# A change to a kernel

A Trainium2 kernel in Tile for eight cores. Each change is traced through the code before it is run; then its result is given, and at the end why.

## The inputs

From the reference program:

~~~python
D_MODEL = 1024
BATCH = 1
SEQ = 256
DEPTH = 2
D_MIX = D_MODEL
LRU_WIDTH = D_MIX // 2
LRU_BLOCKS = 8
LRU_BLOCK_W = LRU_WIDTH // LRU_BLOCKS
LRU_C = 8.0
CONV_WIDTH = 4
CONV_PAD = (CONV_WIDTH // 2, CONV_WIDTH - 1 - CONV_WIDTH // 2)
N_HEADS = 8
N_KV_HEADS = 2
KV_GROUP = N_HEADS // N_KV_HEADS
HEAD_DIM = (D_MIX - LRU_WIDTH) // N_HEADS
ATT_WIDTH = N_HEADS * HEAD_DIM
KV_WIDTH = N_KV_HEADS * HEAD_DIM
WINDOW = 128
BLOCK = 128
N_BUCKETS = 32
MAX_DISTANCE = 128
D_FF = ((8 * D_MODEL // 3 + 255) // 256) * 256
FFN_RES = 0.5
EPS = 1e-6
NEG_INF = -1e30
D_IN = 2 * LRU_WIDTH + ATT_WIDTH + 2 * KV_WIDTH
SPLITS = (LRU_WIDTH, 2 * LRU_WIDTH, 2 * LRU_WIDTH + ATT_WIDTH, 2 * LRU_WIDTH + ATT_WIDTH + KV_WIDTH)
kernel_name = 'hymba_style_rglru_swa_macaron_encoder'
~~~

The reference program's inputs, by name, type and shape, before any split over the cores:

~~~text
x: bfloat16 [1, 256, 1024]
ffn1_norm: bfloat16 [2, 1024]
ffn1_w_gate: bfloat16 [2, 1024, 2816]
ffn1_w_up: bfloat16 [2, 1024, 2816]
ffn1_w_down: bfloat16 [2, 2816, 1024]
mix_norm: bfloat16 [2, 1024]
w_in: bfloat16 [2, 1024, 1792]
conv_w: bfloat16 [2, 4, 512]
conv_b: bfloat16 [2, 512]
lru_w_a: bfloat16 [2, 2, 8, 64, 64]
lru_b_a: bfloat16 [2, 2, 512]
lru_w_x: bfloat16 [2, 2, 8, 64, 64]
lru_b_x: bfloat16 [2, 2, 512]
lru_lambda: bfloat16 [2, 2, 512]
attn_sink: bfloat16 [2, 8]
rel_bias: bfloat16 [32, 8]
lru_out_norm: bfloat16 [2, 512]
attn_out_norm: bfloat16 [2, 512]
w_out: bfloat16 [2, 1024, 1024]
ffn2_norm: bfloat16 [2, 1024]
ffn2_w_gate: bfloat16 [2, 1024, 2816]
ffn2_w_up: bfloat16 [2, 1024, 2816]
ffn2_w_down: bfloat16 [2, 2816, 1024]
final_norm: bfloat16 [1024]
~~~

## The kernel

This version passes the check below.

~~~python
import math
import numpy as np
import ml_dtypes
from concourse import mybir, bass
AF = mybir.ActivationFunctionType
OP = mybir.AluOpType
BF = mybir.dt.bfloat16
F32 = mybir.dt.float32
AXX = mybir.AxisListType.X
ET = mybir.EngineType
CORES = ("core_a", "core_b", "hbm")
EPS = 1e-6
NEG = -1e30
def input_shard_spec():
    last2 = (None, CORES)
    last3 = (None, None, CORES)
    return {
        "ffn1_w_gate": last3, "ffn1_w_up": last3, "ffn1_w_down": last3,
        "ffn2_w_gate": last3, "ffn2_w_up": last3, "ffn2_w_down": last3,
        "w_out": last3,
        "mix_norm": last2, "ffn2_norm": last2, "final_norm": (CORES,),
        "conv_w": last3, "conv_b": last2,
        "lru_w_a": (None, None, CORES, None, None), "lru_w_x": (None, None, CORES, None, None),
        "lru_b_a": last3, "lru_b_x": last3, "lru_lambda": last3,
        "attn_sink": last2, "rel_bias": last2,
    }
def bias_table():
    d = np.arange(512) - 255
    n = np.abs(d)
    nf = np.maximum(n, 1).astype(np.float32)
    large = 8 + (np.log(nf / np.float32(8)) / np.float32(math.log(16)) * np.float32(8)).astype(np.int32)
    large = np.minimum(large, 15)
    bucket = (d > 0).astype(np.int32) * 16 + np.where(n < 8, n, large)
    tab = np.zeros((33, 512), np.float32)
    ok = n <= 128
    tab[bucket[ok], np.arange(512)[ok]] = 1.0
    tab[32, ~ok] = NEG
    return tab.astype(ml_dtypes.bfloat16)
def kernel(tc, ins, outs):
    nc = tc.nc
    out = outs[0]
    GROUPS = [list(range(8))]
    V, S, P, T = nc.vector, nc.scalar, nc.gpsimd, nc.tensor
    tab_dram = nc.inline_tensor(bias_table(), name="bias_tab")
    skew = nc.dram_tensor("skew_scratch", [128, 512], BF)
    pid = nc.sync.partition_id()
    pcol = nc.sync.snap(pid * 64)
    kcol = nc.sync.snap((pid // 4) * 64)
    fcol = nc.sync.snap(pid * 128)
    with tc.sbuf_pool(name="const", bufs=1) as cp, tc.sbuf_pool(name="tmp", bufs=2) as tp, \
            tc.sbuf_pool(name="mix", bufs=1) as mp, \
            tc.psum_pool(name="psg", bufs=4) as pg4, \
            tc.psum_pool(name="psq", bufs=2) as pq2, tc.psum_pool(name="psd", bufs=2) as pd2, \
            tc.manual_schedule(engines={ET.PE, ET.Activation, ET.DVE, ET.Pool, ET.SP}):
        def ps(pool, dt=F32):
            return pool.tile([128, 512] if dt == F32 else [128, 1024], dt, name="ps", tag="ps")
        def ctile(shape, dt, name):
            return cp.tile(shape, dt, name=name)
        xd = {e: [ctile([128, 8, 128], BF, f"xd{e}_{n}") for n in range(2)] for e in (1, 2, 3, 4, 5, 6)}
        sd = {e: [ctile([128, 8, 1], F32, f"sd{e}_{n}") for n in range(2)] for e in (1, 2, 3, 4, 5, 6)}
        hd = {f: [ctile([128 if c < 2 else 96, 8, 128], BF, f"hd{f}_{n}_{c}") for n in range(2) for c in range(3)] for f in range(2)}
        yd = [ctile([128, 8, 256], BF, f"yd{l}") for l in range(2)]
        ysd = [ctile([128, 8, 4], F32, f"ysd{l}") for l in range(2)]
        shared = [t[:] for d in (xd, sd, hd) for v in d.values() for t in v] + [t[:] for t in yd + ysd]
        def dep(a, b):
            tc.add_manual_dep(a.ins, b.ins.name, mybir.DependencyInfo(mybir.DependencyClass.Sync, mybir.DependencyReason.DATA), reason="load window")
        def load(dst, src, after=None, eng=None):
            d = (eng or nc.sync).dma_start(out=dst, in_=src)
            if after is not None:
                dep(d, after)
        xf = ctile([128, 2, 1024], BF, "xf")
        g0row = ctile([8, 128], BF, "g0row")
        lamr = ctile([2, 128], BF, "lamr")
        rows = ctile([15, 128], BF, "rows")
        goro = ctile([16, 128], BF, "goro")
        brow = ctile([1, 2, 128], BF, "brow")
        mg = ctile([65, 2, 2, 5, 128], BF, "mg")
        frow = ctile([1, 128], BF, "frow")
        srow = ctile([1, 2], BF, "srow")
        rb = ctile([33, 1], BF, "rb")
        tab = ctile([33, 512], BF, "tab")
        wab = ctile([64, 2, 2, 128], BF, "wab")
        xo = ctile([128, 2, 128], BF, "xo")
        xin = ins["x"][0].rearrange("(n p) d -> p n d", p=128)
        V.memset(rows[:], 0.0)
        load(xf[:, 0, :], xin[:, 0, :])
        load(xf[:, 1, :], xin[:, 1, :])
        load(g0row[:], ins["ffn1_norm"][0].rearrange("(k p) -> k p", p=128))
        load(lamr[:].rearrange("l (d c) -> l d c", d=2), ins["lru_lambda"][:, :, :])
        small = [(rows[0:2, :], ins["mix_norm"][:, :]), (rows[2:4, :], ins["ffn2_norm"][:, :]),
                 (goro[:, 0:64], ins["attn_out_norm"].rearrange("l (r c) -> (l r) c", c=64)),
                 (goro[:, 64:128], ins["lru_out_norm"].rearrange("l (r c) -> (l r) c", c=64)),
                 (rows[5:6, 0:64], ins["conv_b"][0:1, :]), (rows[10:11, 0:64], ins["conv_b"][1:2, :]),
                 (rows[6:10, 0:64], ins["conv_w"][0]), (rows[11:15, 0:64], ins["conv_w"][1]),
                 (rb[0:32, :], ins["rel_bias"][:, :])]
        small2 = [(brow[:, :, 0:64], ins["conv_b"].rearrange("(o l) c -> o l c", o=1)),
                  (brow[:, :, 64:128], ins["conv_b"].rearrange("(o l) c -> o l c", o=1)),
                  (mg[64:65, :, 0, 0, :].rearrange("o l (d c) -> o l d c", d=2), ins["lru_b_a"].rearrange("(o l) d c -> o l d c", o=1)),
                  (mg[64:65, :, 1, 0, :].rearrange("o l (d c) -> o l d c", d=2), ins["lru_b_x"].rearrange("(o l) d c -> o l d c", o=1)),
                  (frow[:], ins["final_norm"].rearrange("(o f) -> o f", o=1)),
                  (srow[:], ins["attn_sink"].rearrange("l o -> o l"))]
        wgu, wd0, wd1 = {}, {}, {}
        for f in range(4):
            wgu[f] = ctile([128, 8, 2, 352], BF, f"wgu{f}")
            wd0[f] = ctile([128, 8, 256], BF, f"wd0{f}")
            wd1[f] = ctile([96, 8, 128], BF, f"wd1{f}")
        FN = [("ffn1", 0), ("ffn2", 0), ("ffn1", 1), ("ffn2", 1)]
        def load_gu1(f, k0, k1, j, after=None):
            pre, l = FN[f]
            nm = ("_w_gate", "_w_up")[j]
            load(wgu[f][:, k0:k1, j, :], ins[pre + nm][l].rearrange("(k p) f -> p k f", p=128)[:, k0:k1, :], after)
        def load_gu(f, k0, k1, after=None):
            for j in range(2):
                load_gu1(f, k0, k1, j, after)
        def load_d1(f, i, after=None):
            pre, l = FN[f]
            d = ins[pre + "_w_down"][l].rearrange("(r i) f -> r i f", r=8)
            r0 = i % 2 * 4
            if i < 2:
                load(wd0[f][:, r0:r0 + 4], d[r0:r0 + 4, 0:256, :].rearrange("r (p m) f -> p r (m f)", m=2), after)
            else:
                load(wd1[f][:, r0:r0 + 4], d[r0:r0 + 4, 256:352, :].rearrange("r p f -> p r f"), after)
        win = {l: ctile([128, 8, 5, 64], BF, f"win{l}") for l in range(2)}
        wo = {l: ctile([128, 8, 128], BF, f"wo{l}") for l in range(2)}
        def load_win(l, js, after=None):
            w = ins["w_in"][l]
            a = w[:, 0:1536].rearrange("(k p) (j c) -> p k j c", p=128, c=512)
            b = w[:, 1536:1792].rearrange("(k p) (j c) -> p k j c", p=128, c=128)
            for j in js:
                src = a[:, :, j, bass.ds(pcol, 64)] if j < 3 else b[:, :, j - 3, bass.ds(kcol, 64)]
                load(win[l][:, :, j, :], src, after)
        def load_wo(l, after=None):
            o = ins["w_out"][l]
            load(wo[l][64:128], o[0:512, :].rearrange("(r p) f -> p r f", p=64), after)
            load(wo[l][0:64], o[512:1024, :].rearrange("(r p) f -> p r f", p=64), after)
        load_gu(0, 0, 2)
        load_gu(0, 2, 5)
        load_gu(0, 5, 8)
        for i in range(4):
            load_d1(0, i)
        load(tab[:], tab_dram[:, :])
        load(xo[:], xin[:, :, bass.ds(fcol, 128)])
        load(rows[4:5, :], ins["ffn1_norm"][1:2, bass.ds(fcol, 128)])
        load(wab[:, 0].rearrange("c l (d j) -> c l d j", d=2), ins["lru_w_a"].rearrange("l d o c j -> (o c) l d j"))
        load(wab[:, 1].rearrange("c l (d j) -> c l d j", d=2), ins["lru_w_x"].rearrange("l d o c j -> (o c) l d j"))
        load_win(0, range(3))
        wrm = ctile([128, 512], BF, "wrm")
        V.memset(wrm[:], 0.0)
        ident_f = ctile([128, 128], F32, "ident_f")
        P.memset(ident_f[:], 0.0)
        P.affine_select(out=ident_f[:], in_=ident_f[:], compare_op=OP.not_equal, fill=1.0, base=0,
                        pattern=[[-1, 128]], channel_multiplier=1)
        ident = ctile([128, 128], BF, "ident")
        V.tensor_copy(ident[:], ident_f[:])
        ones_b = ctile([65, 256], BF, "ones_b")
        V.memset(ones_b[:], 1.0)
        one_c = ctile([128, 1], BF, "one_c")
        V.memset(one_c[:], 1.0)
        nhalf = ctile([128, 2], F32, "nhalf")
        V.memset(nhalf[:], -0.5)
        selF = ctile([128, 128], BF, "selF")
        selR = ctile([128, 128], BF, "selR")
        P.memset(selF[:], 0.0)
        P.memset(selR[:], 0.0)
        P.tensor_scalar(out=selF[0:64, 64:128], in0=ident[0:64, 0:64], scalar1=0.5, scalar2=1.0, op0=OP.mult, op1=OP.mult)
        P.tensor_scalar(out=selR[64:128, 64:128], in0=ident[64:128, 64:128], scalar1=0.5, scalar2=1.0, op0=OP.mult, op1=OP.mult)
        P.memset(rb[32:33, :], 1.0)
        xp = ctile([64, 259], BF, "xp")
        P.memset(xp[:], 0.0)
        for a in small + small2[:4]:
            load(*a, eng=nc.gpsimd)
        dact = ctile([1, 2], F32, "dact")
        V.memset(dact[:], 0.5)
        def preload(func):
            S.activation(out=dact[:, 1:2], in_=dact[:, 0:1], func=func)
        preload(AF.Exp)
        def warm(k, pool=None):
            pw = ps(pool or pq2)
            for i in range(k):
                T.matmul(pw[:], lhsT=wrm[:, 0:128], rhs=wrm[:], start=True, stop=True)
        warm(7)
        s_half = ctile([128, 2], F32, "s_half")
        s_neg = ctile([128, 2], F32, "s_neg")
        pgt = ps(pd2, BF)
        T.transpose(pgt[:, 8:10], lamr[:], ident[0:2, 0:2])
        T.transpose(pgt[:, 0:8], g0row[:], ident[0:8, 0:8])
        gl0 = ctile([128, 10], F32, "gl0")
        V.tensor_copy(gl0[:], pgt[:, 0:10])
        lam = gl0[:, 8:10]
        al = ctile([128, 2], F32, "al")
        ml = ctile([128, 2], F32, "ml")
        V.tensor_scalar(out=ml[:], in0=lam, scalar1=-1.0, scalar2=0.0, op0=OP.mult, op1=OP.max)
        V.scalar_tensor_tensor(out=al[:], in0=ml[:], scalar=2.0, in1=lam, op0=OP.mult, op1=OP.add)
        el = ctile([128, 2], F32, "el")
        S.activation(out=el[:], in_=al[:], func=AF.Exp, scale=-1.0)
        xT0 = ctile([128, 8, 2, 128], BF, "xT0")
        def xt0(k):
            px = ps(pd2 if k % 2 else pq2, BF)
            for n in range(2):
                T.transpose(px[:, n * 128:(n + 1) * 128], xf[:, n, k * 128:(k + 1) * 128], ident[:])
            src = px[:, 0:256].rearrange("p (n t) -> p n t", n=2)
            if k in (5, 7):
                S.activation(out=xT0[:, k], in_=src, func=AF.Copy, scale=gl0[:, k:k + 1])
            else:
                V.tensor_scalar(out=xT0[:, k], in0=src, scalar1=gl0[:, k:k + 1], scalar2=None, op0=OP.mult)
        rstd = {}
        def make_rstd(e, n, v):
            r = ctile([128, 1], F32, f"rstd{e}_{n}")
            P.tensor_tensor(out=r[:], in0=v[:], in1=nhalf[:, 0:1], op=OP.pow)
            rstd[e, n] = r
        junk, junk2 = (ctile([128, 1024], BF, f"junk{i}") for i in range(2))
        ss0 = [ctile([128, 1], F32, f"ss0{n}") for n in range(2)]
        def first_rstd():
            V.scalar_tensor_tensor(out=junk2[:], in0=xf[:, 1, :], scalar=1.0, in1=xf[:, 1, :], op0=OP.mult, op1=OP.mult, accum_out=ss0[1][:])
            for n in range(2):
                v = tp.tile([128, 1], F32, name="v")
                V.tensor_scalar(out=v[:], in0=ss0[n][:], scalar1=1.0 / 1024, scalar2=EPS, op0=OP.mult, op1=OP.add)
                make_rstd(0, n, v)
        col = ctile([128, 15], F32, "col")
        hg = ctile([128, 5], F32, "hg")
        gco = ctile([128, 16], BF, "gco")
        epsc = ctile([128, 1], F32, "epsc")
        V.memset(epsc[:], EPS)
        cdiag = ctile([64, 2, 4, 64], BF, "cdiag")
        gfin = ctile([128, 128], F32, "gfin")
        bias = ctile([128, 2, 258], BF, "bias")
        sinkc = ctile([128, 2], F32, "sinkc")
        GI = {1: 0, 2: 2, 3: 4, 4: 1, 5: 3}
        xres, xg = [None, None], [None, None]
        pcs = []
        def cols_mm():
            pc = ps(pd2, BF)
            pcs.append(pc)
            T.transpose(pc[:, 0:15], rows[:], ident[0:15, 0:15])
            T.transpose(pc[:, 272:288], goro[:], ident[0:16, 0:16])
            for n in range(2):
                T.transpose(pc[:, 16 + n * 128:144 + n * 128], xo[:, n, :], ident[:])
        def setup_cols():
            pc = pcs[0]
            V.tensor_copy(col[:], pc[:, 0:15])
            V.tensor_scalar(out=hg[:], in0=col[:, 0:5], scalar1=0.5, scalar2=None, op0=OP.mult)
            V.tensor_copy(gco[:], pc[:, 272:288])
            px = pc[:, 16:272]
            for n in range(2):
                xres[n] = tp.tile([128, 128], F32, name=f"xr{n}")
                V.tensor_copy(xres[n][:], px[:, n * 128:(n + 1) * 128])
        def taps(out, mat, c, n, eng):
            w = out.shape[-1]
            eng.tensor_tensor(out=out, in0=mat.unsqueeze(1).to_broadcast([64, n, w]), in1=col[0:64, c:c + n].unsqueeze(2).to_broadcast([64, n, w]), op=OP.mult)
        def setup_conv(l):
            taps(cdiag[:, l], ident[0:64, 0:64], 6 + 5 * l, 4, P)
            taps(mg[0:64, l, 0], wab[:, 0, l, :], 5 + 5 * l, 5, P)
        def setup_conv2(l, eng):
            taps(mg[0:64, l, 1], wab[:, 1, l, :], 5 + 5 * l, 5, eng)
        rbb = ctile([33, 128], BF, "rbb")
        bv = ctile([128, 512], BF, "bv")
        pbs = []
        def bias_row():
            V.tensor_copy(rbb[:], rb[:, 0:1].to_broadcast([33, 128]))
        def bias_mm():
            pb = ps(pd2)
            pbs.append(pb)
            T.matmul(pb[:], lhsT=rbb[:], rhs=tab[:], start=True, stop=True)
        def bias_out():
            S.activation(out=bv[:], in_=pbs[0][:], func=AF.Copy)
        def bias_skew(after):
            load(skew[:, :], bv[:], after)
            load(bias[:, :, 0:256], bass.AP(skew[:, :].tensor, 255, [[511, 128], [-128, 2], [1, 256]]))
        def set_sink(l):
            V.tensor_copy(bias[:, :, 256:257], sinkc[:, l:l + 1].to_broadcast([128, 2]).unsqueeze(2))
        def setup_rows():
            pb = ps(pq2)
            T.matmul(pb[:, 0:128], lhsT=ones_b[0:1, 0:128], rhs=frow[:], start=True, stop=True)
            T.matmul(pb[:, 128:130], lhsT=ones_b[0:1, 0:128], rhs=srow[:], start=True, stop=True)
            V.tensor_copy(gfin[:], pb[:, 0:128])
            V.tensor_copy(sinkc[:], pb[:, 128:130])
            set_sink(0)
        with tc.collective(replica_groups=GROUPS, shared_outs=shared, sems=64) as cc:
            used = [0]
            pend, late = [], []
            def flush():
                while pend:
                    pend.pop(0)()
            def bcast(dst, src, pat):
                i = used[0]
                used[0] += 1
                cc.remote_dma_broadcast_einops(dst, src, remote_sem=cc.sems[i], repeat=pat)
                cc.wait_inc(cc.sems[i], 16, acquire=[dst])
            def rr(e, n):
                if e == 0:
                    return
                v = tp.tile([128, 1], F32, name="v")
                jk = tp.tile([128, 8], F32, name="jk")
                V.tensor_scalar(out=jk[:], in0=sd[e][n][:, :, 0], scalar1=1.0 / 1024, scalar2=EPS,
                                op0=OP.mult, op1=OP.add, accum_out=v[:])
                make_rstd(e, n, v)
            pub, hooks = {}, {}
            def set_xg(e, n):
                if e in GI:
                    xg[n] = tp.tile([128, 128], F32, name=f"xg{n}")
                    P.tensor_scalar(out=xg[n][:], in0=xres[n][:], scalar1=col[:, GI[e]:GI[e] + 1], scalar2=1.0, op0=OP.mult, op1=OP.mult)
            def publish(e, n, p, half):
                xs = tp.tile([128, 128], BF, name="xs")
                g = (hg if half else col)[:, GI[e]:GI[e] + 1]
                xn = tp.tile([128, 128], F32, name=f"xr{n}")
                def total():
                    V.scalar_tensor_tensor(out=xn[:], in0=p, scalar=0.5 if half else 1.0, in1=xres[n][:], op0=OP.mult, op1=OP.add)
                    xres[n] = xn
                first = False
                if first:
                    total()
                pub[e, n] = V.scalar_tensor_tensor(out=xs[:], in0=p, scalar=g, in1=xg[n][:], op0=OP.mult, op1=OP.add)
                bcast(xd[e][n][:], xs[:], "R p t -> S p R t")
                if not first:
                    total()
                sq = tp.tile([128, 128], BF, name="sqx")
                S.activation(out=sq[:], in_=xn[:], func=AF.Square)
                def rest():
                    pss = ps(pq2)
                    T.matmul(pss[:, 0:1], lhsT=sq[:], rhs=one_c[:], start=True, stop=True)
                    ssc = tp.tile([128, 1], F32, name="ssc")
                    c = V.tensor_copy(ssc[:], pss[:, 0:1])
                    if (e, n) in hooks:
                        hooks[e, n](c)
                    bcast(sd[e][n][:], ssc[:].rearrange("p (o f) -> p o f", o=1)[:, 0, :], "R p f -> S p R f")
                    set_xg(e + 1, n)
                return rest
            def publish_final(n, p):
                xn = tp.tile([128, 128], F32, name=f"xr{n}")
                V.scalar_tensor_tensor(out=xn[:], in0=p, scalar=0.5, in1=xtok[n][:], op0=OP.mult, op1=OP.add)
                ssc = tp.tile([128, 1], F32, name="ssc")
                jq = tp.tile([128, 128], BF, name="jq")
                S.activation(out=jq[:], in_=xn[:], func=AF.Square, accum_out=ssc[:])
                xs = tp.tile([128, 128], BF, name="xs")
                V.tensor_tensor(out=xs[:], in0=xn[:], in1=gfin[:], op=OP.mult)
                bcast(sd[6][n][:], ssc[:].rearrange("p (o f) -> p o f", o=1)[:, 0, :], "R p f -> S p R f")
                bcast(xd[6][n][:], xs[:], "R p t -> S p R t")
            xtok = {}
            def make_xtok():
                for n in range(2):
                    pt = ps(pq2)
                    T.transpose(pt[:, 0:128], xres[n][:], ident_f[:])
                    xtok[n] = ctile([128, 128], F32, f"xtok{n}")
                    S.activation(out=xtok[n][:], in_=pt[:, 0:128], func=AF.Copy)
            def xT(e, n, k):
                return xT0[:, k, n, :] if e == 0 else xd[e][n][:, k, :]
            def ffn(f, e, early=None, last=None, gap=None):
                w = wgu[f]
                tokmaj = f == 3
                pm, hh = {}, {}
                WD = (128, 128, 96)
                def reg(n, c):
                    if e > 0:
                        return pm[n, c][:, 0:2 * WD[c]]
                    p = pm[n, c % 2]
                    return p[:, 0:256] if c < 2 else p[:, 256:448]
                def mm(n, c, k):
                    rhs = w[:, k, :, 256:352] if c == 2 else w[:, k, :, c:256:2]
                    T.matmul(reg(n, c), lhsT=xT(e, n, k), rhs=rhs, start=(k == 0 and e > 0), stop=(k == 7), skip_group_check=(e == 0))
                def ev(n, c):
                    r = rstd[e, n][:]
                    W = WD[c]
                    s = tp.tile([128, W], BF, name=f"s{c}")
                    hh[n, c] = tp.tile([128, W], BF, name=f"h{c}")
                    p = reg(n, c)
                    S.activation(out=s[:], in_=p[:, 0:W], func=AF.Silu, scale=r)
                    V.scalar_tensor_tensor(out=hh[n, c][:], in0=p[:, W:2 * W], scalar=r, in1=s[:], op0=OP.mult, op1=OP.mult)
                def tr(n, c):
                    W = 128 if c < 2 else 96
                    q = ps(pq2, BF)
                    T.transpose(q[0:W, 0:128], hh[n, c][:], ident[:])
                    hs = tp.tile([W, 128], BF, name=f"hs{c}")
                    i = V.tensor_copy(hs[:], q[0:W, 0:128])
                    bcast(hd[f % 2][n * 3 + c][:], hs[:], "R p t -> S p R t")
                    return i
                pdn = {}
                def dn(n, c, r0=0, r1=8):
                    for R in range(r0, r1):
                        a, b = hd[f % 2][n * 3 + c][:, R, :], wd1[f][:, R, :] if c == 2 else wd0[f][:, R, c * 128:(c + 1) * 128]
                        if not tokmaj:
                            a, b = b, a
                        T.matmul(pdn[n][:, 0:128], lhsT=a, rhs=b, start=(c == 0 and R == 0), stop=(c == 2 and R == 7))
                def fin(n):
                    if tokmaj:
                        publish_final(n, pdn[n][:, 0:128])
                        return None
                    return publish(e + 1, n, pdn[n][:, 0:128], True)
                rr(e, 0)
                for n in range(2):
                    for b in range(3 if e > 0 else 2):
                        pm[n, b] = ps(pd2 if b == 2 else pg4)
                if e == 0:
                    for b in pm.values():
                        T.matmul(b[:], lhsT=wrm[:, 0:128], rhs=wrm[:], start=True, stop=False, skip_group_check=True)
                    S.activation(out=junk[:], in_=xf[:, 0, :], func=AF.Square, accum_out=ss0[0][:])
                    preload(AF.Silu)
                    def mmk(n, k):
                        for c in range(3):
                            mm(n, c, k)
                    xt0(0)
                    xt0(1)
                    xt0(2)
                    for n, k, x in ((0, 0, 3), (0, 1, 4), (1, 0, 5), (1, 1, 6), (0, 2, 7)):
                        mmk(n, k)
                        xt0(x)
                    first_rstd()
                    bias_row()
                    for n, k in ((0, 3), (0, 4), (1, 2), (1, 3), (0, 5), (0, 6), (0, 7)):
                        mmk(n, k)
                    for a in small2[4:]:
                        load(*a, eng=nc.gpsimd)
                    for c in range(3):
                        ev(0, c)
                    for k in (4, 5, 6, 7):
                        for c in range(3):
                            mm(1, c, k)
                        if k > 4:
                            tr(0, k - 5)
                    ev(1, 0)
                    warm(2)
                    ev(1, 1)
                    tr(1, 0)
                    ev(1, 2)
                    bias_mm()
                    load_win(0, (3,), tr(1, 1))
                    bias_out()
                    cols_mm()
                    tr(1, 2)
                    setup_cols()
                    pdn[0], pdn[1] = ps(pd2), ps(pg4)
                    dn(0, 0)
                    setup_rows()
                    for n in range(2):
                        set_xg(1, n)
                    setup_conv(0)
                    dn(0, 1)
                    dn(0, 2)
                else:
                    for c in range(3):
                        for k in range(8):
                            mm(0, c, k)
                            if k == 7 and c == 0:
                                flush()
                            if k == 4 and c == 2:
                                tr(0, 0)
                        ev(0, c)
                        if c == 1:
                            rr(e, 1)
                            if f == 1:
                                while late:
                                    late.pop()()
                    for c in range(3):
                        for k in range(8):
                            mm(1, c, k)
                            if c == 0 and k in (1, 5):
                                i = tr(0, 1 + k // 5)
                                if gap and k == 5:
                                    gap(i)
                            if c == 2 and k == 1:
                                tr(1, 0)
                        ev(1, c)
                    pdn[0], pdn[1] = ps(pg4), ps(pg4)
                    dn(0, 0, 0, 3)
                    tr(1, 1)
                    dn(0, 0, 3, 8)
                    dn(0, 1, 0, 5)
                    tr(1, 2)
                    dn(0, 1, 5, 8)
                    dn(0, 2)
                if tokmaj:
                    make_xtok()
                if f == 0:
                    S.activation(out=el[:], in_=el[:], func=AF.Ln, bias=1.0)
                    V.scalar_tensor_tensor(out=s_half[:], in0=ml[:], scalar=1.0, in1=el[:], op0=OP.mult, op1=OP.add)
                    V.tensor_scalar(out=s_neg[:], in0=s_half[:], scalar1=4.0, scalar2=None, op0=OP.mult)
                    V.tensor_scalar(out=s_half[:], in0=s_half[:], scalar1=-4.0, scalar2=None, op0=OP.mult)
                if f in (0, 2):
                    preload(AF.Exp)
                r = fin(0)
                if early:
                    early()
                dn(1, 0)
                dn(1, 1)
                if r:
                    r()
                dn(1, 2)
                if tokmaj:
                    rr(6, 0)
                r = fin(1)
                if last:
                    last()
                if r:
                    pend.append(r)
                if e == 0:
                    pend.append(lambda: setup_conv2(0, V))
                    late.append(lambda: (setup_conv(1), setup_conv2(1, P)))
            def mixer(l, e, after_y):
                w = win[l]
                gs = slice(64, 128)
                t12, prt, t3 = [ps(pg4), ps(pg4)], ps(pg4), ps(pg4)
                pr = prt[:, 0:256]
                pcv, pax, pxx = ps(pd2), ps(pd2), t3
                G = mp.tile([128, 128], F32, name="G")
                g2 = mp.tile([128, 128], F32, name="g2")
                gt = mp.tile([128, 128], F32, name="gt")
                gp = (gs, slice(0, 64))
                GC = math.sqrt(2.0 / math.pi)
                qs = mp.tile([64, 256], BF, name="qs")
                ks = mp.tile([64, 256], BF, name="ks")
                vs = mp.tile([128, 2, 64], BF, name="vs")
                pl = []
                def conv(n, p=None, j=None):
                    p = pcv if p is None else p
                    lo, hi = ((0, 126), (126, 256))[n]
                    for i in range(4):
                        mv = xp[:, lo + i:hi + i]
                        f, r = (cdiag[:, l, i, :], cdiag[:, l, i, :]) if j is None else (mg[0:64, l, j, i + 1, 0:64], mg[0:64, l, j, i + 1, 64:128])
                        T.matmul(p[0:64, lo:hi], lhsT=f, rhs=mv, start=False, stop=(i == 3), skip_group_check=True)
                        T.matmul(p[64:128, 256 - hi:256 - lo], lhsT=r, rhs=mv[:, ::-1], start=False, stop=(i == 3), skip_group_check=True)
                def gate_bias(j):
                    p = (pax, pxx)[j]
                    T.matmul(p[:, 0:256], lhsT=mg[:, l, j, 0, :], rhs=ones_b[:], start=True, stop=False, skip_group_check=True)
                T.matmul(pcv[:, 0:256], lhsT=brow[:, l, :], rhs=ones_b[0:1, :], start=True, stop=False, skip_group_check=True)
                rr(e, 0)
                for n in range(2):
                    h = slice(n * 128, (n + 1) * 128)
                    for k in range(8):
                        T.matmul(t12[n][:, 0:128], lhsT=w[:, k, 0:2, :], rhs=xT(e, n, k), start=(k == 0), stop=(k == 7))
                    for k in range(8):
                        if n == 0 and k == 5:
                            flush()
                        T.matmul(t12[n][:, 128:256], lhsT=w[:, k, 2:4, :], rhs=xT(e, n, k), start=(k == 0), stop=(k == 7))
                    if n == 0:
                        gate_bias(0)
                    else:
                        cs = mp.tile([128, 256], F32, name="cs")
                        S.activation(out=cs[:], in_=t12[1][:, 0:256], func=AF.Copy)
                        conv(0, pax, 0)
                    T.matmul(pr[:, h], lhsT=rstd[e, n][:, 0:1].to_broadcast([128, 128]), rhs=ident_f[:], start=True, stop=True)
                    if n:
                        R, cc_ = pr[:, h], cs
                        gate_bias(1)
                        conv(0, pxx, 1)
                    else:
                        cc_ = t12[n]
                        R = mp.tile([128, 128], F32, name="prs")
                        S.activation(out=R[:], in_=pr[:, h], func=AF.Copy)
                        rr(e, 1)
                    q = cc_[:, 128:256]
                    V.tensor_tensor(out=xp[:, 2 + n * 128:130 + n * 128], in0=cc_[0:64, 0:128], in1=R[0:64], op=OP.mult)
                    V.scalar_tensor_tensor(out=qs[:, h], in0=q[0:64], scalar=0.125, in1=R[0:64], op0=OP.mult, op1=OP.mult)
                    V.tensor_tensor(out=ks[:, h], in0=q[64:128], in1=R[64:128], op=OP.mult)
                    V.tensor_tensor(out=G[gp[n]], in0=cc_[gs, 0:128], in1=R[gs], op=OP.mult)
                P.tensor_tensor(out=g2[:], in0=G[:], in1=G[:], op=OP.mult)
                P.tensor_scalar(out=g2[:], in0=g2[:], scalar1=0.044715, scalar2=1.0, op0=OP.mult, op1=OP.add)
                P.tensor_tensor(out=g2[:], in0=g2[:], in1=G[:], op=OP.mult)
                conv(1, pax, 0)
                conv(1, pxx, 1)
                for m in range(2):
                    p = ps(pq2)
                    T.matmul(p[:, 0:257], lhsT=ident[:], rhs=bias[:, m, 0:257], start=True, stop=False, skip_group_check=True)
                    T.matmul(p[:, 0:256], lhsT=qs[:, m * 128:(m + 1) * 128], rhs=ks[:], start=False, stop=True, skip_group_check=True)
                    pl.append(p)
                warm(2, pg4)
                conv(0)
                conv(1)
                t3 = ps(pg4)
                for n in range(2):
                    for k in range(8):
                        T.matmul(t3[:, n * 64:(n + 1) * 64], lhsT=xT(e, n, k), rhs=w[:, k, 4, :], start=(k == 0), stop=(k == 7))
                warm(2, pg4)
                ng, pe, rs = {}, {}, {}
                def neg(n):
                    ng[n] = mp.tile([128, 1], F32, name=f"ng{n}")
                    V.tensor_reduce(out=ng[n][:], in_=pl[n][:, 0:257], axis=AXX, op=OP.max, negate=True)
                for n in range(2):
                    pe[n] = mp.tile([128, 258], BF, name=f"pe{n}")
                    rs[n] = mp.tile([128, 1], F32, name=f"rs{n}")
                def softexp(n):
                    S.activation(out=pe[n][:, 0:257], in_=pl[n][:, 0:257], func=AF.Exp, bias=ng[n][:], accum_out=rs[n][:])
                Tr = mp.tile([128, 256], F32, name="Tr")
                S.activation(out=Tr[:], in_=pax[:, 0:256], func=AF.Tanh, scale=0.5)
                L = mp.tile([128, 256], F32, name="L")
                V.tensor_scalar(out=L[:], in0=Tr[:], scalar1=1.0, scalar2=s_half[:, l:l + 1], op0=OP.add, op1=OP.mult)
                Ti = mp.tile([128, 256], F32, name="Ti")
                S.activation(out=Ti[:], in_=pxx[:, 0:256], func=AF.Tanh, scale=0.5)
                neg(0)
                neg(1)
                th = mp.tile([128, 256], F32, name="th")
                S.activation(out=th[:], in_=Tr[:], func=AF.Tanh, scale=s_neg[:, l:l + 1], bias=s_neg[:, l:l + 1])
                av = mp.tile([128, 256], F32, name="av")
                S.activation(out=av[:], in_=L[:], func=AF.Exp)
                softexp(0)
                S.activation(out=gt[:], in_=g2[:], func=AF.Tanh, scale=GC)
                softexp(1)
                a2 = mp.tile([128, 256], F32, name="a2")
                V.tensor_tensor(out=a2[:], in0=av[:], in1=av[:], op=OP.mult)
                m = mp.tile([128, 256], F32, name="m")
                V.scalar_tensor_tensor(out=m[:], in0=a2[:], scalar=1.0, in1=th[:], op0=OP.add, op1=OP.mult)
                P.tensor_tensor(out=wo[l][:], in0=wo[l][:], in1=gco[:, l * 8:l * 8 + 8].unsqueeze(2).to_broadcast([128, 8, 128]), op=OP.mult)
                sq = mp.tile([128, 256], BF, name="sq")
                S.activation(out=sq[:], in_=m[:], func=AF.Sqrt, scale=0.25)
                ptp = [ps(pg4, BF) for _ in range(2)]
                for n in range(2):
                    V.reciprocal(rs[n][:], rs[n][:])
                    pn = mp.tile([128, 256], BF, name=f"pn{n}")
                    V.tensor_scalar(out=pn[:], in0=pe[n][:, 0:256], scalar1=rs[n][:], scalar2=None, op0=OP.mult)
                    for kt in range(2):
                        T.transpose(ptp[kt][:, n * 128:n * 128 + 128], pn[:, kt * 128:(kt + 1) * 128], ident[:])
                wv = mp.tile([128, 256], BF, name="wv")
                V.scalar_tensor_tensor(out=wv[:], in0=Ti[:], scalar=1.0, in1=pcv[:, 0:256], op0=OP.add, op1=OP.mult)
                warm(1)
                V.tensor_copy(vs[:].rearrange("p n c -> p (n c)"), t3[:, 0:128])
                pT = [mp.tile([128, 256], BF, name=f"pT{kt}") for kt in range(2)]
                V.tensor_scalar(out=pT[0][:], in0=ptp[0][:, 0:256], scalar1=rstd[e, 0][:], scalar2=None, op0=OP.mult)
                S.activation(out=pT[1][:], in_=ptp[1][:, 0:256], func=AF.Copy, scale=rstd[e, 1][:])
                pat = ps(pg4)
                for kt in range(2):
                    T.matmul(pat[0:64, 0:256], lhsT=vs[:, kt, :], rhs=pT[kt][:], start=(kt == 0), stop=(kt == 1))
                uv = mp.tile([128, 256], BF, name="uv")
                V.tensor_tensor(out=uv[:], in0=wv[:], in1=sq[:], op=OP.mult)
                hsc = mp.tile([128, 256], BF, name="hsc")
                V.tensor_tensor_scan(hsc[:], av[:], uv[:], 0.0, OP.mult, OP.add)
                gl = mp.tile([128, 256], F32, name="gl")
                for n in range(2):
                    V.scalar_tensor_tensor(out=gl[gs, n * 128:(n + 1) * 128], in0=gt[gp[n]], scalar=1.0, in1=G[gp[n]], op0=OP.add, op1=OP.mult)
                yb = mp.tile([128, 256], BF, name="yb")
                sqy = mp.tile([128, 256], BF, name="sqy")
                yss = mp.tile([128, 4], F32, name="yss")
                def ysum(j):
                    hp = slice(j * 64, j * 64 + 64)
                    pys = ps(pq2)
                    for n in range(2):
                        T.matmul(pys[:, n:n + 1], lhsT=sqy[hp, n * 128:(n + 1) * 128], rhs=one_c[hp, :], start=True, stop=True)
                    return V.tensor_copy(yss[:, 2 * j:2 * j + 2], pys[:, 0:2])
                S.activation(out=yb[0:64], in_=pat[0:64, 0:256], func=AF.Copy)
                bcast(yd[l][0:64], yb[0:64], "R p t -> S p R t")
                S.activation(out=sqy[0:64], in_=pat[0:64, 0:256], func=AF.Square)
                ph = ps(pd2)
                T.matmul(ph[:, 0:256], lhsT=selF[:], rhs=hsc[:], start=True, stop=False)
                T.matmul(ph[:, 0:256], lhsT=selR[:], rhs=hsc[:][:, ::-1], start=False, stop=True)
                warm(1)
                V.tensor_tensor(out=yb[gs], in0=ph[gs, 0:256], in1=gl[gs], op=OP.mult)
                bcast(yd[l][64:128], yb[gs], "R p t -> S p R t")
                V.tensor_tensor(out=sqy[gs], in0=yb[gs], in1=yb[gs], op=OP.mult)
                ysum(0)
                warm(1)
                c = ysum(1)
                bcast(ysd[l][:], yss[:], "R p f -> S p R f")
                after_y(c)
                yv = mp.tile([128, 4], F32, name="yv")
                V.tensor_reduce(out=yv[:], in_=ysd[l][:].rearrange("p r f -> p f r"), axis=AXX, op=OP.add)
                yq = mp.tile([128, 4], F32, name="yq")
                pa, pb = [ps(pg4), ps(pg4)], [ps(pg4), ps(pg4)]
                def om(p, n, j):
                    hp = slice(j * 64, j * 64 + 64)
                    for R in range(8):
                        T.matmul(p[n][:, 0:128], lhsT=yd[l][hp, R, n * 128:(n + 1) * 128], rhs=wo[l][hp, R, :], start=(R == 0), stop=(R == 7))
                om(pa, 0, 0)
                om(pa, 1, 0)
                om(pb, 0, 1)
                om(pb, 1, 1)
                sb = {}
                def out_copy(j, n):
                    sb[j, n] = mp.tile([128, 128], BF, name=f"sb{j}{n}")
                    S.activation(out=sb[j, n][:], in_=(pa, pb)[j][n][:, 0:128], func=AF.Copy)
                out_copy(0, 0)
                S.activation(out=yq[:], in_=yv[:], func=AF.Sqrt, scale=1.0 / 512, bias=epsc[:])
                out_copy(0, 1)
                out_copy(1, 0)
                out_copy(1, 1)
                yrs = mp.tile([128, 4], F32, name="yrs")
                V.reciprocal(yrs[:], yq[:])
                rest, pts = [], []
                for n in range(2):
                    dg = mp.tile([128, 2, 128], BF, name=f"dg{n}")
                    for j in range(2):
                        V.tensor_scalar(out=dg[:, j, :], in0=ident[:], scalar1=yrs[:, 2 * j + n:2 * j + n + 1], scalar2=None, op0=OP.mult)
                    pts.append(ps(pd2))
                    for j in range(2):
                        T.matmul(pts[n][:, 0:128], lhsT=sb[j, n][:], rhs=dg[:, j, :], start=(j == 0), stop=(j == 1))
                for n in range(2):
                    rest.append(publish(e + 1, n, pts[n][:, 0:128], False))
                preload(AF.Silu)
                warm(4)
                for r in rest:
                    r()
            def w_m0(c):
                load_wo(0, c)
                load_gu(1, 0, 4, c)
                load_gu(1, 4, 8, c)
                for i in range(2):
                    load_d1(1, i, c)
            def w_m1(c):
                load_win(1, (4,), c)
                load_wo(1, c)
                load_gu(3, 0, 4, c)
                load_gu(3, 4, 8, c)
                for i in range(2):
                    load_d1(3, i, c)
            hooks[1, 1] = w_m0
            hooks[2, 1] = lambda c: [load_gu1(2, *a, c) for a in ((0, 4, 1), (4, 8, 0), (4, 8, 1))]
            hooks[3, 0] = lambda c: load_win(1, (1,), c)
            hooks[3, 1] = lambda c: (load_d1(2, 2, c), load_win(1, (0,), c))
            hooks[4, 1] = w_m1
            ffn(0, 0, early=lambda: bias_skew(pub[1, 0]), last=lambda: load_win(0, (4,), pub[1, 1]))
            mixer(0, 1, lambda c: (load_d1(1, 2, c), load_d1(1, 3, c), load_gu1(2, 0, 4, 0, c)))
            set_sink(1)
            ffn(1, 2, early=lambda: load_win(1, (3,), pub[3, 0]), last=lambda: load_d1(2, 1, pub[3, 1]), gap=lambda c: load_d1(2, 0, c))
            ffn(2, 3, gap=lambda c: (load_d1(2, 3, c), load_win(1, (2,), c)))
            mixer(1, 4, lambda c: [load_d1(3, i, c) for i in (2, 3)])
            ffn(3, 5)
            rr(6, 1)
            for n in range(2):
                for j in range(2):
                    o = (junk, junk2)[n][:, j * 512:(j + 1) * 512]
                    i = xd[6][n][:, 4 * j:4 * j + 4].rearrange("p r f -> p (r f)")
                    V.tensor_scalar(out=o, in0=i, scalar1=rstd[6, n][:], scalar2=None, op0=OP.mult)
                    (nc.scalar if n and j else nc.sync).dma_start(out=out[0, n * 128:(n + 1) * 128, j * 512:(j + 1) * 512], in_=o)
~~~

## The check

Each version is built for the chip and then run in the instruction-level simulator with its race detector on. The run must end, and the outputs must be finite and agree with the reference within bounds. A version can fail by a data race, a semaphore race, a deadlock, NaN or inf, wrong values, a read of memory that it has not written, or a refusal by the build. The simulator fills memory that was never written with NaN and refuses most reads of bytes that still belong to an earlier tile. Tile gives a tile its slot at its first write; tiles of one tag take their slots in the order in which the code first writes them, while other ready work may be reordered; a deadlock over slots is found when the kernel is built.

## Change 1, to the kernel above

~~~diff
--- before.py
+++ after.py
@@ -56,7 +56,7 @@
             return pool.tile([128, 512] if dt == F32 else [128, 1024], dt, name="ps", tag="ps")
         def ctile(shape, dt, name):
             return cp.tile(shape, dt, name=name)
-        xd = {e: [ctile([128, 8, 128], BF, f"xd{e}_{n}") for n in range(2)] for e in (1, 2, 3, 4, 5, 6)}
+        xd = {e: [ctile([128, 8, 130 if e == 6 and n == 0 else 128], BF, f"xd{e}_{n}") for n in range(2)] for e in (1, 2, 3, 4, 5, 6)}
         sd = {e: [ctile([128, 8, 1], F32, f"sd{e}_{n}") for n in range(2)] for e in (1, 2, 3, 4, 5, 6)}
         hd = {f: [ctile([128 if c < 2 else 96, 8, 128], BF, f"hd{f}_{n}_{c}") for n in range(2) for c in range(3)] for f in range(2)}
         yd = [ctile([128, 8, 256], BF, f"yd{l}") for l in range(2)]
@@ -291,7 +291,7 @@
                     return
                 v = tp.tile([128, 1], F32, name="v")
                 jk = tp.tile([128, 8], F32, name="jk")
-                V.tensor_scalar(out=jk[:], in0=sd[e][n][:, :, 0], scalar1=1.0 / 1024, scalar2=EPS,
+                V.tensor_scalar(out=jk[:], in0=(xd[6][0][:, :, 128:130].bitcast(F32) if (e, n) == (6, 0) else sd[e][n][:])[:, :, 0], scalar1=1.0 / 1024, scalar2=EPS,
                                 op0=OP.mult, op1=OP.add, accum_out=v[:])
                 make_rstd(e, n, v)
             pub, hooks = {}, {}
@@ -331,10 +331,13 @@
                 ssc = tp.tile([128, 1], F32, name="ssc")
                 jq = tp.tile([128, 128], BF, name="jq")
                 S.activation(out=jq[:], in_=xn[:], func=AF.Square, accum_out=ssc[:])
-                xs = tp.tile([128, 128], BF, name="xs")
-                V.tensor_tensor(out=xs[:], in0=xn[:], in1=gfin[:], op=OP.mult)
-                bcast(sd[6][n][:], ssc[:].rearrange("p (o f) -> p o f", o=1)[:, 0, :], "R p f -> S p R f")
-                bcast(xd[6][n][:], xs[:], "R p t -> S p R t")
+                xs = tp.tile([128, 130], BF, name="xs6")[:, 0:128 if n else 130]
+                V.tensor_tensor(out=xs[:, 0:128], in0=xn[:], in1=gfin[:], op=OP.mult)
+                if n:
+                    bcast(sd[6][n][:], ssc[:].rearrange("p (o f) -> p o f", o=1)[:, 0, :], "R p f -> S p R f")
+                else:
+                    S.activation(out=xs[:, 128:130].bitcast(F32), in_=ssc[:], func=AF.Copy)
+                bcast(xd[6][n][:], xs, "R p t -> S p R t")
             xtok = {}
             def make_xtok():
                 for n in range(2):
@@ -484,8 +487,6 @@
                 if r:
                     r()
                 dn(1, 2)
-                if tokmaj:
-                    rr(6, 0)
                 r = fin(1)
                 if last:
                     last()
@@ -535,12 +536,10 @@
                     else:
                         cs = mp.tile([128, 256], F32, name="cs")
                         S.activation(out=cs[:], in_=t12[1][:, 0:256], func=AF.Copy)
-                        conv(0, pax, 0)
                     T.matmul(pr[:, h], lhsT=rstd[e, n][:, 0:1].to_broadcast([128, 128]), rhs=ident_f[:], start=True, stop=True)
                     if n:
                         R, cc_ = pr[:, h], cs
-                        gate_bias(1)
-                        conv(0, pxx, 1)
+                        conv(0, pax, 0)
                     else:
                         cc_ = t12[n]
                         R = mp.tile([128, 128], F32, name="prs")
@@ -554,13 +553,17 @@
                 P.tensor_tensor(out=g2[:], in0=G[:], in1=G[:], op=OP.mult)
                 P.tensor_scalar(out=g2[:], in0=g2[:], scalar1=0.044715, scalar2=1.0, op0=OP.mult, op1=OP.add)
                 P.tensor_tensor(out=g2[:], in0=g2[:], in1=G[:], op=OP.mult)
-                conv(1, pax, 0)
-                conv(1, pxx, 1)
-                for m in range(2):
+                def logits(m):
                     p = ps(pq2)
                     T.matmul(p[:, 0:257], lhsT=ident[:], rhs=bias[:, m, 0:257], start=True, stop=False, skip_group_check=True)
                     T.matmul(p[:, 0:256], lhsT=qs[:, m * 128:(m + 1) * 128], rhs=ks[:], start=False, stop=True, skip_group_check=True)
                     pl.append(p)
+                gate_bias(1)
+                conv(1, pax, 0)
+                conv(0, pxx, 1)
+                logits(0)
+                conv(1, pxx, 1)
+                logits(1)
                 warm(2, pg4)
                 conv(0)
                 conv(1)
@@ -582,14 +585,14 @@
                 S.activation(out=Tr[:], in_=pax[:, 0:256], func=AF.Tanh, scale=0.5)
                 L = mp.tile([128, 256], F32, name="L")
                 V.tensor_scalar(out=L[:], in0=Tr[:], scalar1=1.0, scalar2=s_half[:, l:l + 1], op0=OP.add, op1=OP.mult)
-                Ti = mp.tile([128, 256], F32, name="Ti")
-                S.activation(out=Ti[:], in_=pxx[:, 0:256], func=AF.Tanh, scale=0.5)
                 neg(0)
                 neg(1)
                 th = mp.tile([128, 256], F32, name="th")
                 S.activation(out=th[:], in_=Tr[:], func=AF.Tanh, scale=s_neg[:, l:l + 1], bias=s_neg[:, l:l + 1])
                 av = mp.tile([128, 256], F32, name="av")
                 S.activation(out=av[:], in_=L[:], func=AF.Exp)
+                Ti = mp.tile([128, 256], F32, name="Ti")
+                S.activation(out=Ti[:], in_=pxx[:, 0:256], func=AF.Tanh, scale=0.5)
                 softexp(0)
                 S.activation(out=gt[:], in_=g2[:], func=AF.Tanh, scale=GC)
                 softexp(1)
@@ -710,10 +713,12 @@
             ffn(2, 3, gap=lambda c: (load_d1(2, 3, c), load_win(1, (2,), c)))
             mixer(1, 4, lambda c: [load_d1(3, i, c) for i in (2, 3)])
             ffn(3, 5)
+            rr(6, 0)
             rr(6, 1)
             for n in range(2):
                 for j in range(2):
                     o = (junk, junk2)[n][:, j * 512:(j + 1) * 512]
-                    i = xd[6][n][:, 4 * j:4 * j + 4].rearrange("p r f -> p (r f)")
-                    V.tensor_scalar(out=o, in0=i, scalar1=rstd[6, n][:], scalar2=None, op0=OP.mult)
+                    o3 = o.rearrange("p (r f) -> p r f", f=128)
+                    i = xd[6][n][:, 4 * j:4 * j + 4, 0:128]
+                    V.tensor_scalar(out=o3, in0=i, scalar1=rstd[6, n][:], scalar2=None, op0=OP.mult)
                     (nc.scalar if n and j else nc.sync).dma_start(out=out[0, n * 128:(n + 1) * 128, j * 512:(j + 1) * 512], in_=o)
~~~

### Trace

1. Hunks, in order.
 - H1: `xd[6][0]` becomes [128, 8, 130] BF, 2080 bytes a partition instead of 2048. It is a shared tensor.
 - H2: `rr(6, 0)` reads columns 128:130 of `xd[6][0]` as F32 instead of `sd[6][0]`.
 - H3: `publish_final` gets a new tmp tag `xs6` of [128, 130]. For n=0 the `sd` broadcast is replaced by a ScalarE copy of `ssc` into columns 128:130.
 - H4: `rr(6, 0)` leaves `ffn`.
 - H5: in `mixer`, `conv(0, pax, 0)` goes behind the n=1 `pr` matmul; `gate_bias(1)` and `conv(0, pxx, 1)` leave the loop.
 - H6: `logits(m)` is a function, interleaved with the convs.
 - H7: `Ti` moves behind `av` on ScalarE.
 - H8: `rr(6, 0)` comes after `ffn(3, 5)`, and the output scaling uses 3-D views.

2. H1 and H3 shapes. `[:, 0:128 if n else 130]` parses as 0:(128 if n else 130), so n=0 gives [128, 130] and n=1 gives [128, 128]. The destinations are [128, 8, 130] and [128, 8, 128]. Under `"R p t -> S p R t"`, t is 130 on both sides for n=0 and 128 for n=1. Sender R lands at byte R*260: R=0 at 0, R=4 at 1040, R=7 at 1820, ending at 2080, the tile's end. In bounds. Growth is 32 bytes plus two `xs6` slots of 288 bytes (260 padded to a multiple of 32).
 A rough total of const (about 171 KB), tmp (about 11 KB) and mix (about 20 KB) lies about 10 KB below the usable 208 KiB, so half a KiB of growth does not reach it.

3. H3 operands. `S.activation(out=xs[:, 128:130].bitcast(F32), in_=ssc[:], func=AF.Copy)`: two BF16 become one F32, so out is [128, 1], as is in. The byte offset is 256, a multiple of 4, and the Trainium skill's SBUF page asks only for element alignment. ScalarE may read and write SBUF. Who writes `xs` before the broadcast? Columns 0:128 come from VectorE and 128:130 from ScalarE, both ahead of `bcast(xd[6][n][:], xs, ...)`. All 130 columns are written for n=0; for n=1 columns 128:130 stay unwritten, but the slice stops at 128. `ssc` comes from the preceding `accum_out` on the same engine; that read-after-write lies on a tile, so its wait is generated.

4. H2 operand. In F32 units the view starts at 64 and its row step is 65: rows at bytes 256, 516, ..., 2076. The last read covers 2076:2080. After `[:, :, 0]` the shape is [128, 8], matching `jk`. Each read is at a multiple of 4. The value is the raw F32 sum of squares, moved as bytes with equal dtype on both ends, so no rounding to BF16 enters.
 Could the halves read as BF16 be NaN? The low half of an F32 can have eight ones where BF16 keeps its exponent, about one in 256, so some of 1024 values may look like NaN or inf to a BF16 view. Which instruction evaluates them so? Only the broadcast carries them with that type, and it does no arithmetic. `rr` reads F32, and the output scaling stops at column 128. Whether the simulator inspects the payload of a broadcast for NaN is not shown. No printed line turns the pattern into an arithmetic value; a residual doubt stays.

5. H3 and H4 semaphores. Each `bcast` takes a fresh `cc.sems[i]` and waits 16 on it. One call fewer shifts later indices alike on every core, and fewer of 64 are used. For n=0 the wait acquires the whole of `xd[6][0][:]`, which includes the bytes `rr(6, 0)` reads. So the sum of squares is ordered behind the same increment as the data. `sd[6][0]` stays in `shared` with neither writer nor reader, so no unwritten read arises. Were those destination bytes in use earlier on any core? `xd[6]` is written only here. Closed.

6. H4 and H8. `rstd[6, 0]` has its only reader in the closing loop, and `rr(6, 0)` now stands directly before `rr(6, 1)`, ahead of that loop. Tags `v` and `jk` have two slots and the calls use two tiles each. Moving a VectorE wait later removes work before `fin(1)`; `fin(1)` itself needs only `pdn[1]`, `xtok[1]` and `gfin`. No new cycle.

7. H8 views. `o` is [128, 512], split by f=128 into [128, 4, 128]. `i` is `xd[6][n][:, 4j:4j+4, 0:128]`, also [128, 4, 128]; j=0 takes R 0..3, j=1 R 4..7. Output column order r*128+f equals the old flat order. For n=0 the row step 130 skips the packed words, which a flat view would have included.

8. H5 reads of `xp`. `conv(0, ...)` reads `xp[:, i:126+i]`, i to 3, so columns 0 to 128. Trip n=0 writes 2:130 and the memset supplies 0 and 1. Thus the later issue position of `conv(0, pxx, 1)`, after the n=1 write of 130:258, changes no bytes. `conv(1, ...)` reads 126 to 258, with 258 from the memset, and is issued after both trips.

9. H5 and H6 accumulation. For `pax`: `gate_bias(0)` with start=True in trip n=0, then conv(0) in trip n=1, then conv(1). For `pxx`: `gate_bias(1)`, conv(0), conv(1). Could an interleaved start=True clear another group's bits? The Trainium skill's PSUM page says `first_mm` clears the whole bank on the quadrants written. `pax` is in pd2, `pxx` in pg4, and the logits tiles in pq2: separate banks. conv(0) fills columns 0:126 of the lower half and 130:256 of the upper; conv(1) fills 126:256 and 0:130. Each column gets its four taps once. `logits(0)` between the two `pxx` convs touches neither bank.

10. Slots. First writes in pg4 are, before and after, `t12[0]`, `prt`, `t12[1]`, `pxx`, then the `warm` tile. `gate_bias(1)` still uses the old `t3` through `pxx`, and the rebinding of `t3` follows. Four live tiles fit four slots. The `warm` tile needs one released; `t12[0]` has its last readers in trip n=0 on VectorE and ScalarE, which wait for nothing PE issues later. In pq2 the order remains pl[0], pl[1]. `flush()` in trip n=0 still precedes `gate_bias(1)`, so `setup_conv2` has written `mg[..., 1, ...]` by then.

11. Cycles through `logits(0)`. PE waits there for `ks` of n=1; VectorE needs `cs` and the n=1 `pr`, both fed by matmuls issued earlier. `conv(1, pxx, 1)` behind it needs only `xp`. Closed.

12. H7. ScalarE now runs Tr, th, av, Ti, softexp(0). `av` waits for L, and VectorE makes L from Tr before `neg(0)`. `neg` needs logits that PE finishes without Ti. The reader of Ti, `wv`, is issued later on VectorE. The `pxx` slot is held until Ti; if `ptp` needs that slot, its transposes already depend on `softexp(0)`, behind Ti on ScalarE's FIFO. No loop.

13. Weighing. Every mixer move keeps producers ahead of readers and banks apart. The riskiest new access is the F32 view of `xd[6][0][:, :, 128:130]`; it closes through the ScalarE copy into `xs` and the acquire of the whole `xd[6][0][:]`. The only open doubt is the BF16-typed payload that may look like NaN in transit, which no printed line makes a fault. The forecast is a pass.

Verdict before the run: it passes the check (chance of passing: 80 in 100).

### Result

The version produced NaN or inf.

~~~text
concourse.bass_interp.WorkerFailure: Worker process crashed during simulation: 3 (exit code 1)
Worker 3 raised bass_rust.NonfiniteError: xs6_1857 has 1 nan elements, 0.006009615384615385%
~~~

## Trying a fix

Step 4 names the fault: `xs6_1857` has 1 NaN in 128*130 = 16640 elements, 0.0060096 percent, likely the low half of one F32 `ssc` viewed as BF. The payload needs F32 as its declared type: finite BF pairs and the sum stay finite there.

~~~diff
--- before.py
+++ after.py
@@ -57,5 +57,5 @@
         def ctile(shape, dt, name):
             return cp.tile(shape, dt, name=name)
-        xd = {e: [ctile([128, 8, 130 if e == 6 and n == 0 else 128], BF, f"xd{e}_{n}") for n in range(2)] for e in (1, 2, 3, 4, 5, 6)}
+        xd = {e: [ctile([128, 8, 65 if (e, n) == (6, 0) else 128], F32 if (e, n) == (6, 0) else BF, f"xd{e}_{n}") for n in range(2)] for e in (1, 2, 3, 4, 5, 6)}
         sd = {e: [ctile([128, 8, 1], F32, f"sd{e}_{n}") for n in range(2)] for e in (1, 2, 3, 4, 5, 6)}
         hd = {f: [ctile([128 if c < 2 else 96, 8, 128], BF, f"hd{f}_{n}_{c}") for n in range(2) for c in range(3)] for f in range(2)}
@@ -292,5 +292,5 @@
                 v = tp.tile([128, 1], F32, name="v")
                 jk = tp.tile([128, 8], F32, name="jk")
-                V.tensor_scalar(out=jk[:], in0=(xd[6][0][:, :, 128:130].bitcast(F32) if (e, n) == (6, 0) else sd[e][n][:])[:, :, 0], scalar1=1.0 / 1024, scalar2=EPS,
+                V.tensor_scalar(out=jk[:], in0=xd[6][0][:, :, 64] if (e, n) == (6, 0) else sd[e][n][:, :, 0], scalar1=1.0 / 1024, scalar2=EPS,
                                 op0=OP.mult, op1=OP.add, accum_out=v[:])
                 make_rstd(e, n, v)
@@ -332,11 +332,12 @@
                 jq = tp.tile([128, 128], BF, name="jq")
                 S.activation(out=jq[:], in_=xn[:], func=AF.Square, accum_out=ssc[:])
-                xs = tp.tile([128, 130], BF, name="xs6")[:, 0:128 if n else 130]
-                V.tensor_tensor(out=xs[:, 0:128], in0=xn[:], in1=gfin[:], op=OP.mult)
+                xw = tp.tile([128, 65], F32, name="xs6")
+                xs = xw[:, 0:64].bitcast(BF)
+                V.tensor_tensor(out=xs, in0=xn[:], in1=gfin[:], op=OP.mult)
                 if n:
                     bcast(sd[6][n][:], ssc[:].rearrange("p (o f) -> p o f", o=1)[:, 0, :], "R p f -> S p R f")
                 else:
-                    S.activation(out=xs[:, 128:130].bitcast(F32), in_=ssc[:], func=AF.Copy)
-                bcast(xd[6][n][:], xs, "R p t -> S p R t")
+                    S.activation(out=xw[:, 64:65], in_=ssc[:], func=AF.Copy)
+                bcast(xd[6][n][:], xs if n else xw[:], "R p t -> S p R t")
             xtok = {}
             def make_xtok():
@@ -720,5 +721,5 @@
                     o = (junk, junk2)[n][:, j * 512:(j + 1) * 512]
                     o3 = o.rearrange("p (r f) -> p r f", f=128)
-                    i = xd[6][n][:, 4 * j:4 * j + 4, 0:128]
+                    i = xd[6][n][:, 4 * j:4 * j + 4, :] if n else xd[6][n][:, 4 * j:4 * j + 4, 0:64].bitcast(BF)
                     V.tensor_scalar(out=o3, in0=i, scalar1=rstd[6, n][:], scalar2=None, op0=OP.mult)
                     (nc.scalar if n and j else nc.sync).dma_start(out=out[0, n * 128:(n + 1) * 128, j * 512:(j + 1) * 512], in_=o)
~~~

An F32 word takes its exponent from its upper BF half, and every product written there is finite, so none of the 65 words can read as NaN; the sum is read at its own type. Bytes per row stay 260 and 2080 per partition, with counts and order unchanged. The new risk is the narrowing `bitcast(BF)` of a strided slice, which no earlier line tried. It is small, as the widening form already built. Chance of passing: 85 in 100.

The patched version passed the check.

The pass confirms that an F32 declaration for `xs6` and `xd[6][0]`, narrowed by `bitcast(BF)`, gets through the check; the patched version was not run on a chip. It only quiets the check: the same 260 bytes a row are sent, in the same order, to the same places. Nothing of the change is given up, and no other printed line sends F32 bits as `BF`. The mixer hunks were run only together with the packing.

## Why change 1 failed

The message, whose percentage counts `BF` elements, and the pass with the same bytes declared as F32 show the deciding rule: an element that is non-finite in the dtype of the view through which an instruction or a DMA reads it can fail the check, even in a tile that is only sent on. The NaN is a low half of `ssc`, since the upper half of a finite F32 value is finite as `BF`. Before the change `ssc` travelled in its own F32 broadcast into `sd[6][0]`, so its low bits never stood as a number of their own. On a chip nothing would be harmed: with `BF` on both sides the broadcast is, by the Trainium skill's DMA page, no cast.

The trace in hindsight. Step 4 raised the very fault, even its rate of about "one in 256" over 1024 values, then let it go: "it does no arithmetic" and "No printed line turns the pattern into an arithmetic value". That assumed a NaN counts only where arithmetic meets it. The printed check fails a version by NaN or inf and does not limit that to arithmetic. Taking the step's own rate further, 1024 / 256 gives about four such words across the cores if the low bits are evenly spread, so a failure was near certain once the broadcast's operand is inspected in the dtype of its view, here `BF`.

Step 13 repeated the doubt as "may look like NaN in transit" and still forecast a pass. It ranked the F32 view of `xd[6][0]` as the riskiest access, while the fault lay in the matching bytes of `xs` taken as `BF`. Step 3 checked that all 130 columns were written, but not what value the two packed ones have as `BF`.

The forecast of steps 8 to 12 for the mixer fits the pass of the patched version, which leaves that code alone. Step 10 wrongly names ScalarE among the readers of `t12[0]`: only VectorE reads that tile, and ScalarE copies `pr` and `t12[1]`. The conclusion about the slot stands.

To carry over. When a change makes an instruction or a DMA read bits of one type through a view of another float type, read them in the view's type and multiply the rate of NaN and inf by the number of words: this simulator can reject the tile although no arithmetic uses those elements. For F32 bits read through a BF16 view, that means each half read as BF16.
